# Decoder trunk: gated convolution, sparse ALiBi attention, gated recurrence, layer norms

A Trainium2 kernel in Tile, and a series of changes to it. Each change is traced through the code, then its result is given.

The trunk runs its layers in turn, and every dense product is three float32r matmuls over a high and a low part of each operand. In `prompt_attention` 64 steps `k` (8 channel blocks `c` times 8 row blocks `i`) each compute two heads' scores into `psS`, reduce and exponentiate them into a ring of four SBUF rows, transpose the rows in groups through `psT`, and accumulate the value product in `O2`. Projections (`job`), all but the first for later blocks, are interleaved through `psD`. Every piece of work is an entry of `Plan`, whose keys, together with `after`, give its dependencies: a reader waits for the key's last writer, a writer for the last writer and all readers since. `run` list-schedules the entries by readiness and due value and then calls them in that order, from which Tile derives the semaphores.

## The inputs

The reference program's inputs, by name, type and shape:

~~~text
x_prompt: float32 [1, 1024, 1024]
x_sample: float32 [8, 4, 1024]
cache_nsa_kv: float32 [1, 320, 128, 4, 2, 64]
cache_nsa_win: float32 [1, 8, 512, 2, 2, 64]
state_conv_a: float32 [2, 8, 2, 1024]
state_lru_h: float32 [1, 8, 1024]
state_lru_conv: float32 [1, 8, 3, 1024]
page_table: int32 [8, 32]
ln_g: float32 [4, 1024]
ln_b: float32 [4, 1024]
a_w_in: float32 [2, 1024, 4096]
a_conv_w: float32 [2, 3, 1024]
a_w_out: float32 [2, 1024, 1024]
b_w_in: float32 [1, 1024, 2864]
b_w_cmp: float32 [1, 2, 32, 2, 64]
b_w_out: float32 [1, 1024, 1024]
c_w_in: float32 [1, 1024, 2048]
c_conv_w: float32 [1, 4, 1024]
c_conv_b: float32 [1, 1024]
c_w_a: float32 [1, 4, 256, 256]
c_b_a: float32 [1, 1024]
c_w_x: float32 [1, 4, 256, 256]
c_b_x: float32 [1, 1024]
c_lam: float32 [1, 1024]
c_w_out: float32 [1, 1024, 1024]
~~~

## The kernel

This version passes the check below. Parts that the changes do not touch are left out, as marked.

~~~python
from contextlib import ExitStack
import numpy as np
import concourse.bass as bass
import concourse.tile as tile
from concourse import mybir
F32 = mybir.dt.float32
F32R = mybir.dt.float32r
I32 = mybir.dt.int32
AF = mybir.ActivationFunctionType
ALU = mybir.AluOpType
AX = mybir.AxisListType
PSUM = bass.MemoryType.PSUM
DRAM = bass.MemoryType.DRAM
P = 128
D = 1024
NCH = 8
TP = 1024
TS = 32
T = TP + TS
TC = 352
NB, NT = 8, 4
PAST = 4096
ALPHA = 8 ** 0.25
EPS = 1e-5
BIG = 1e33
LNW = 2112
# ... lines 27 to 73 left out
CST, COLS = shape_constants()
SLOPES = (np.float32(2.0) ** (np.float32(-8.0) * (np.arange(1, 17).astype(np.float32)) / np.float32(16))).astype(np.float32)
R_G, R_B, R_CA, R_CC, R_CB, R_BA, R_BX, R_LAM, R_SA, R_SC, R_H = 0, 4, 8, 14, 18, 19, 20, 21, 22, 54, 78
NROWS = 86
class Trunk:
    def __init__(self, ctx, tc, io):
        self.ctx, self.tc, self.nc, self.io = ctx, tc, tc.nc, io
    def pool(self, name, bufs, stack=None, **kw):
        return (stack or self.ctx).enter_context(self.tc.tile_pool(name=name, bufs=bufs, **kw))
    def setup(self):
        nc = self.nc
        self.cp = self.pool("const", 1)
        self.wp = self.pool("w", 3)
        self.bp = self.pool("big", 17)
        self.dp = self.pool("scratch", 1, space=DRAM)
        self.pre = {}
        self.idf = self.cp.tile([P, P], F32, name="idf")
        from concourse.masks import make_identity
        make_identity(nc, self.idf)
        self.ones_m = self.cp.tile([P, P], F32, name="ones_m")
        nc.vector.memset(self.ones_m, 1.0 / D)
    def work(self, stack, nws, ncc):
        self.nwork = getattr(self, "nwork", 0) + 1
        self.ws = self.pool(f"ws{self.nwork}", nws, stack) if nws else None
        self.cc = self.pool(f"c{self.nwork}", ncc, stack)
    def small(self, stack):
        self.nsmall = getattr(self, "nsmall", 0) + 1
        return self.pool(f"l{self.nsmall}", 1, stack)
    def xt(self, dt=F32R, w=LNW):
        return self.bp.tile([P, w], dt, name="x", tag="big")
    def big(self, dt=F32, w=LNW):
        return self.bp.tile([P, w], dt, name="big", tag="big")
    def wsl(self, w=1088, dt=F32):
        return self.ws.tile([P, w], dt, name="ws", tag="ws")
    def ct(self, w=512, dt=F32):
        return self.cc.tile([P, w], dt, name="c", tag="c")
    def cst(self, name, dst):
        a, b = COLS[name]
        self.nc.sync.dma_start(dst, self.io["cst"][:, a:b])
    def params(self, pm):
        nc, io = self.nc, self.io
        self.PT = self.cp.tile([P, NCH, NROWS], F32, name="PT")
# ... lines 116 to 125 left out
        for h in range(2):
            ps = pm.tile([P, 4, P], F32, name="aux", tag="aux")
# ... lines 128 to 131 left out
    def par(self, c, r):
        return self.PT[:, c, r:r + 1]
    def split(self, hi, lo, src, eng_hi="act", eng_lo="dve"):
        nc = self.nc
        if eng_hi == "act":
            nc.scalar.copy(hi, src)
        else:
            nc.vector.tensor_copy(hi, src)
        e = nc.vector if eng_lo == "dve" else nc.gpsimd
        e.tensor_sub(lo, src, hi.bitcast(F32))
    def get_w(self, key, fn):
        if key not in self.pre:
            self.pre[key] = fn()
        return self.pre.pop(key)
    def fetch(self, items):
        for key, fn in items:
            self.pre[key] = fn()
    def load_w(self, src, lo="dve", piece=None):
        nc = self.nc
        if piece is not None:
            w = self.wp.tile([P, LNW], F32R, name="w", tag="w")[:, 0:2048].rearrange("p (a k f) -> p a k f", a=2, k=8)
# ... lines 153 to 159 left out
        w = self.wp.tile([P, LNW], F32R, name="w", tag="w")[:, 0:2048].rearrange("p (a k f) -> p a k f", a=2, k=8)
        self.split(w[:, 0], w[:, 1], st, "act", lo)
        return w
    def dense(self, ps, w, X, j):
        for _ in self.dense_steps(ps, w, X, slice(j * TC, (j + 1) * TC)):
            pass
    def dense_steps(self, ps, w, X, sl):
        n = 0
        for k in range(NCH):
            xh, xl = X[k][:, 0, sl], X[k][:, 1, sl]
            for a, b in ((w[:, 0, k], xh), (w[:, 0, k], xl), (w[:, 1, k], xh)):
                self.nc.tensor.matmul(ps, a, b, start=n == 0, stop=n == 23)
                n += 1
            if k % 2:
                yield
    def view2(self, t):
        return t[:, 0:2 * T].rearrange("p (a n) -> p a n", a=2)
    def mm(self, pm):
        return pm.tile([P, 512], F32, name="mm", tag="mm")
    def aux(self, pm, dt=F32):
        return pm.tile([P, 512], dt, name="aux", tag="aux")
    def load_x(self, pm):
        nc, io = self.nc, self.io
        X = [self.view2(self.xt()) for _ in range(NCH)]
# ... lines 184 to 201 left out
    def out_phase(self, pm, wsrc, U, X, ln, lp, res=None, spill=None, final=None, nxt=()):
# ... lines 203 to 207 left out
        stat = lp.tile([P, 3, 24], F32, name="stat")
        W = {}
        order = [(c, j) for c in range(5) for j in range(3)] + [(c, j) for j in range(3) for c in (5, 6, 7)]
        PIECES = ((0, 0), (P, 0), (224, 32))
        def norm(j):
# ... lines 213 to 229 left out
            RB = []
# ... lines 231 to 288 left out
    def put_rows(self, pm, SC, n, dests):
        nc = self.nc
        rows = self.wsl(D)
        for h in range(2):
            ps = self.aux(pm)
            for k in range(4):
                nc.tensor.transpose(ps[0:n, k * P:(k + 1) * P], SC[:, 4 * h + k, 0:n], self.idf)
            nc.vector.tensor_copy(rows[0:n, h * 512:(h + 1) * 512], ps[0:n, :])
        for a, b, dst in dests:
            nc.sync.dma_start(dst, rows[a:b, 0:D])
    def layer_a(self, pm, a, X, lp, side=None):
# ... lines 300 to 302 left out
        U = [None] * NCH
        SC = lp.tile([P, NCH, 36], F32, name="SC")
# ... lines 305 to 356 left out
    def first_a(self, a):
        win = self.io["a_w_in"][a]
        return [(("a", a, w, 0), lambda w=w: self.load_w(win[:, w * D:w * D + P])) for w in (0, 2, 3)]
    def softplus(self, lp):
        nc = self.nc
        t = lp.tile([P, 12, NCH], F32, name="sp")
# ... lines 363 to 400 left out
    def layer_c(self, pm, X, lp):
# ... lines 402 to 404 left out
        SC = lp.tile([P, NCH, 36], F32, name="SC")
        sp, hb = self.softplus(lp)
        U = [None] * NCH
        def conv_in(n):
            ucs = []
            for c in (2 * n, 2 * n + 1):
                W = self.get_w(("c", c), lambda: self.load_w(win[:, c * P:(c + 1) * P]))
# ... lines 412 to 441 left out
        def gates(n, ucs):
# ... lines 443 to 445 left out
            wax = self.wp.tile([P, LNW], F32R, name="w", tag="w")[:, 0:2048].rearrange("p (a w k f) -> p a w k f", a=2, w=2, k=2)
            self.split(wax[:, 0], wax[:, 1], st, "act", "dve")
            h2 = self.big()[:, 0:2 * T].rearrange("p (a n) -> p a n", a=2)
            for i in range(2):
                c = 2 * n + i
                rr, ii = [], []
                for j in range(3):
                    sl = slice(j * TC, (j + 1) * TC)
                    for w, lst in ((0, rr), (1, ii)):
                        ps = self.mm(pm)[:, 0:TC]
                        m = 0
                        for k in range(2):
                            wh, wl = (wax[:, a, w, k, i * P:(i + 1) * P] for a in range(2))
                            uh, ul = (ucs[k][:, a, sl] for a in range(2))
                            for a, b in ((wh, uh), (wh, ul), (wl, uh)):
                                nc.tensor.matmul(ps, a, b, start=m == 0, stop=m == 5)
                                m += 1
# ... lines 463 to 491 left out
        def gate_out(n, h2):
            for i in range(2):
                c = 2 * n + i
                W = self.load_w(win[:, D + c * P:D + (c + 1) * P])
                u = self.view2(self.big(F32R))
                U[c] = u
                for j in range(3):
                    sl = slice(j * TC, (j + 1) * TC)
                    ps = self.mm(pm)[:, 0:TC]
                    self.dense(ps, W, X, j)
                    th = self.ct(TC)
                    nc.scalar.activation(th, ps, AF.Tanh, scale=0.5)
                    stt(out=th, in0=th, scalar=1.0, in1=ps, op0=ALU.add, op1=ALU.mult)
                    stt(out=th, in0=th, scalar=0.5, in1=h2[:, i, sl], op0=ALU.mult, op1=ALU.mult)
                    self.split(u[:, 0, sl], u[:, 1, sl], th, "act", "pool")
        prev = None
        for n in range(4):
# ... lines 509 to 517 left out
    def first_c(self):
        win = self.io["c_w_in"][0]
        return [(("c", c), lambda c=c: self.load_w(win[:, c * P:(c + 1) * P])) for c in (0, 1)]
# ... lines 521 to 544 left out
    def cache_setup(self):
        nc, io = self.nc, self.io
        self.raw = self.dp.tile([NB, P, 32, 256], F32, name="raw")
        self.kcd = self.dp.tile([P, NB, 256], F32, name="kcd")
        pt = self.cp.tile([P, NB], I32, name="pt")
# ... lines 550 to 552 left out
        ptf, ix = self.cp.tile([P, NB], F32, name="ptf"), self.cp.tile([P, NB], F32, name="ix")
        nc.vector.tensor_copy(ptf, pt)
        self.cst("idxb", ix)
        idf, idx = self.cp.tile([P, NB, 8], F32, name="idf8"), self.cp.tile([P, NB, 8], I32, name="idx8")
# ... lines 557 to 562 left out
    def compress_part(self, b0):
        nc, io = self.nc, self.io
        acc = self.wsl(1024).rearrange("p (b f) -> p b f", b=4)
        for jg in range(8):
# ... lines 567 to 570 left out
            for b in range(b0, b0 + 4):
                G = self.big()[:, 0:2048]
# ... lines 573 to 587 left out
    def kv_weights(self, half, k2):
        nc = self.nc
        c0, nw = D + 384 * half, 384 + 48 * half
        pool, tag = (self.wp, "w") if k2 < 3 else (self.bp, "big")
        w = pool.tile([P, LNW], F32R, name=tag, tag=tag)[:, 0:4 * nw].rearrange("p (a k f) -> p a k f", a=2, k=2)
        st = self.wsl(2 * nw).rearrange("p (k f) -> p k f", k=2)
        nc.sync.dma_start(st, self.io["b_w_in"][0][k2 * 256:(k2 + 1) * 256, c0:c0 + nw].rearrange("(k p) f -> p k f", p=P))
        self.split(w[:, 0], w[:, 1], st, "act", "dve")
        return w
    def first_b(self):
        win = self.io["b_w_in"][0]
        return [(("q", c), lambda c=c: self.load_w(win[:, c * P:(c + 1) * P])) for c in range(3)]
    def q_stack(self, q, ps, c, sl, n):
        nc = self.nc
        g = c // 4
        rh, rl = slice(64 * g, 64 * g + 64), slice(64 - 64 * g, 128 - 64 * g)
        for hl in range(2):
            sc = -0.125 / float(SLOPES[2 * c + hl])
            src = ps[64 * hl:64 * hl + 64, 0:n]
            nc.scalar.activation(q[rh, hl, sl], src, AF.Copy, scale=sc)
            nc.vector.scalar_tensor_tensor(out=q[rl, hl, sl], in0=src, scalar=sc, in1=q[rh, hl, sl].bitcast(F32), op0=ALU.mult, op1=ALU.subtract)
    def q_tile(self):
        return self.big(F32R)[:, 0:2048].rearrange("p (a n) -> p a n", a=2)
    def b_queries(self, pm, X, bs):
        nc = self.nc
        win = self.io["b_w_in"][0]
        QS = bs.tile([P, NCH, TS], F32, name="QS")
        q0 = self.q_tile()
        for c in range(NCH):
            W = self.get_w(("q", c), lambda: self.load_w(win[:, c * P:(c + 1) * P]))
            for j in range(3) if c == 0 else (3,):
                ps = self.mm(pm)[:, 0:TC]
                if j < 3:
                    self.dense(ps, W, X, j)
# ... lines 622 to 628 left out
    def b_project(self, pm, X, bs, ds, side):
        nc, io = self.nc, self.io
        K = [self.big(F32R).rearrange("p (g n) -> p g n", g=2) for _ in range(2)]
        KL = self.big(F32R).rearrange("p (b n) -> p b n", b=2)
        V = [self.big(F32R)[:, 0:2048].rearrange("p (g t f) -> p g t f", g=2, t=8) for _ in range(2)]
        VC = bs.tile([32, 2, P], F32R, name="VC")
        KN = ds.tile([P, 2, 2, TS], F32R, name="KN")
        VN = ds.tile([32, 2, 2, P], F32R, name="VN")
        G = bs.tile([P, 8, 48], F32, name="G")
        GS = ds.tile([P, 48], F32, name="GSm")
# ... lines 639 to 641 left out
        eb = ds.tile([P, 60], F32, name="eb")
        self.cst("eb", eb)
        m31 = ds.tile([P, 1], F32, name="m31")
# ... lines 645 to 650 left out
        def put_k(br, ps, g0, n):
            off = 32 if br == 0 else 0
            for g in range(2):
                kd = K[br]
                r0, r1 = slice(64 * g, 64 * g + 64), slice(64 - 64 * g, 128 - 64 * g)
                sl = slice(g0, g0 + n)
                nc.scalar.copy(kd[r0, g, sl], ps[r0, 0:n])
                nc.scalar.copy(kd[r1, g, sl], ps[r0, 0:n])
                nc.vector.tensor_sub(KL[r0, br, sl], ps[r0, 0:n], kd[r0, g, sl].bitcast(F32))
        for half in range(2):
            nw = 384 + 48 * half
            Wk = [self.get_w(("kv", half, k2), lambda: self.kv_weights(half, k2)) for k2 in range(4)]
            if half == 0:
                pc = self.aux(pm)[0:32, 0:256]
            for g4 in range(3):
                tts = range(4 * g4, min(4 * g4 + 4, 9))
                kn = []
                for tt in tts:
                    t0 = tt * P if tt < 8 else T - P
                    ps = self.mm(pm)[:, 0:nw]
                    n = 0
                    for k in range(NCH):
# ... lines 673 to 678 left out
                    kv = self.ct(nw)
                    if half == 0:
                        nc.scalar.copy(kv, ps)
                    else:
# ... lines 683 to 688 left out
                    if tt < 8:
                        if half == 0:
                            nc.sync.dma_start(rows_p[t0:t0 + P, 0:384], kv)
                            pr = self.ct(256)
# ... lines 693 to 701 left out
                    else:
                        smp = kv[96:128]
                        if half == 0:
                            nc.sync.dma_start(rows_s[:, 0:384], smp)
                        else:
# ... lines 707 to 713 left out
                    kn.append(kv)
                kc0 = 256 if half == 0 else 128
                br = half
                off = 32 if br == 0 else 0
                ps = self.aux(pm)
# ... lines 719 to 722 left out
                else:
                    self.split(KN[:, br, 0], KN[:, br, 1], ps[:, 96:128], "act", "dve")
            if half == 0:
                kc = self.ct(256)
                nc.vector.tensor_copy(kc[0:32], pc)
# ... lines 728 to 733 left out
    def scores(self, ps, QB, ks, pr, n):
        m = 0
        for s in range(2):
            kh, kl = ks[s]
            for a, k in ((0, kh), (0, kl), (1, kh)):
                self.nc.tensor.matmul(ps[:, 0:n], QB[:, a, 2 * pr + s], k, start=m == 0, stop=m == 5)
                m += 1
    def decode_gates(self, pm, B, bs):
        nc = self.nc
        ghm = bs.tile([P, 16], F32, name="ghm")
# ... lines 744 to 746 left out
        gm = bs.tile([32, 48], F32, name="gm")
        nc.vector.tensor_copy(gm, B["GS"][96:128])
        GR = bs.tile([P, 4, 3], F32, name="GR")
# ... lines 750 to 762 left out
    def decode_prepare(self, pm, QS, bs):
        nc, io = self.nc, self.io
        ts = nc.vector.tensor_scalar
        srow = bs.tile([P, 1], F32, name="srow")
# ... lines 767 to 769 left out
        QB = self.big(F32R)[:, 0:2048].rearrange("p (a b m) -> p a b m", a=2, b=NB)
# ... lines 771 to 786 left out
        PC, DM = pcd[:, 0], pcd[:, 1]
        st = bs.tile([P, 4, 24], F32, name="dst")
# ... lines 789 to 819 left out
    def decode_scores(self, pm, B, bs, pr, out):
        nc, io, Dc = self.nc, self.io, self.Dc
        QB, GR, KN = Dc["QB"], Dc["GR"], B["KN"]
        st = bs.tile([P, 32], F32, name="st", tag="st", bufs=2)
        SN = bs.tile([P, 96], F32, name="SN", tag="SN", bufs=2)
# ... lines 825 to 827 left out
        def keys(srcs):
            k = self.wp.tile([P, LNW], F32R, name="w", tag="w")[:, 0:2048].rearrange("p (s a n) -> p s a n", s=2, a=2)
            for s in range(2):
                tp = self.aux(pm)
                for i in range(4):
                    nc.tensor.transpose(tp[:, i * P:(i + 1) * P], srcs[s][i], self.idf)
                self.split(k[:, s, 0], k[:, s, 1], tp, "act", "dve")
            return [(k[:, s, 0], k[:, s, 1]) for s in range(2)]
        S = [self.xt(F32)[:, 0:2048].rearrange("p (g f) -> p g f", g=4) for _ in range(2)]
# ... lines 837 to 847 left out
        self.cst("wb", wb)
        ps = self.mm(pm)
        self.scores(ps, QB, ks, pr, 512)
        SW = self.ct(512)
        nc.vector.tensor_tensor_reduce(out=SW, in0=ps, in1=wb, scale=1.0, scalar=st[:, 9:10], op0=ALU.add, op1=ALU.min, accum_out=st[:, 10:11])
        yield
        for jg in range(8):
# ... lines 855 to 860 left out
            for i in range(4):
                nc.gpsimd.tensor_scalar(bj[:, i], Dc["DM"][:, pr], -float(4 * jg + i), Dc["srow"], op0=ALU.add, op1=ALU.mult)
            ps = self.mm(pm)
            self.scores(ps, QB, ks, pr, 512)
            nc.vector.tensor_tensor_reduce(out=S[jg // 4][:, jg % 4], in0=ps, in1=bj.rearrange("p j n -> p (j n)"), scale=1.0, scalar=3e38,
# ... lines 866 to 889 left out
    def decode_values(self, pm, B, bs, pr, A, OS):
        nc, Dc = self.nc, self.Dc
        VN = B["VN"]
        S, SN, SW, wr = A["S"], A["SN"], A["SW"], A["wr"]
        fold = bs.tile([P, 64], F32, name="fold", tag="fold", bufs=1)
        self.cst("fold", fold)
        O = [pm.tile([P, 512], F32, name="oo", tag="oo")[:, 0:256] for _ in range(2)]
        cnt = [0, 0]
        total = 32 + 1 + 4 + 2
        def pv(ws, vs, n=P):
            k = len(ws)
            tp = self.aux(pm)
            for i, w in enumerate(ws):
                nc.tensor.transpose(tp[0:n, i * P:(i + 1) * P], w, self.idf)
            pt = self.wsl(1024, F32R)[:, 0:k * 256].rearrange("p (i s a r) -> p i s a r", i=k, s=2, a=2)
            src = tp[0:n, 0:k * P].rearrange("p (i s r) -> p i s r", i=k, s=2)
            nc.scalar.copy(pt[0:n, :, :, 0, :], src)
            nc.vector.tensor_sub(pt[0:n, :, :, 1, :], src, pt[0:n, :, :, 0, :].bitcast(F32))
            for i in range(k):
                for s in range(2):
                    nc.tensor.matmul(O[s], pt[0:n, i, s].rearrange("p a r -> p (a r)"), vs[s][i], start=cnt[s] == 0, stop=cnt[s] == total - 1)
                    cnt[s] += 1
        def vsplit(src):
            out = [[], []]
            for s in range(2):
                v = self.wsl(1024, F32R).rearrange("p (j a f) -> p j a f", j=4, a=2)
                self.split(v[:, :, 0], v[:, :, 1], src[:, s], "act" if s else "dve", "pool")
                out[s] = [v[:, i].rearrange("p a f -> p (a f)") for i in range(4)]
            return out
# ... lines 919 to 953 left out
    def decode(self, pm, B, bs, OS):
        prev = None
        for pr in range(5):
            A = {}
            sg = self.decode_scores(pm, B, bs, pr, A) if pr < 4 else iter(())
            vg = self.decode_values(pm, B, bs, pr - 1, prev, OS) if prev is not None else iter(())
            while True:
                a, b = next(sg, 0), next(vg, 0)
                if a == 0 and b == 0:
                    break
            prev = A
    def prompt_attention(self, ctx, B, X, q0, OS, ud, bs):
        nc = self.nc
        K, KL, V, VC, G = B["K"], B["KL"], B["V"], B["VC"], B["G"]
        win = self.io["b_w_in"][0]
        psS = self.pool("psS", 2, ctx, space=PSUM)
        psT = self.pool("psT", 2, ctx, space=PSUM)
        psO = self.pool("psO", 1, ctx, space=PSUM)
        psD = self.pool("psD", 1, ctx, space=PSUM)
        zd = self.dp.tile([NCH, P, T], F32, name="zd")
        pp = self.pool("att", 1, ctx)
        C0, W0, S0 = 0, 60, 60 + 320
        NPOS = S0 + 1024
        slot = [self.big(), self.big(), self.wp.tile([P, LNW], F32, name="w", tag="w")]
        posm = slot[0][:, 0:NPOS]
        self.cst("posm", posm)
        ring = [t[:, 0:1696] for t in slot[1:]] + [pp.tile([P, 1696], F32, name=f"pr{i}") for i in range(2)]
        rest = [slot[0][:, NPOS + i * TC:NPOS + (i + 1) * TC] for i in range(2)] + [t[:, 1696:1696 + TC] for t in slot[1:]]
        rest.append(pp.tile([P, TC], F32, name="prest"))
        NR, NHL = 4, 4
        ofs, wst, tht = rest[0:2], rest[2:4], rest[4]
        zt = pp.tile([P, 2 * P], F32, name="zt")
        Q = {0: q0}
        O2 = psO.tile([P, 512], F32, name="O")[:, 0:256]
        plan = Plan(OFF)
        add = plan.add
        cnt = {"A": 0, "T": 0, "HL": 0, "wst": 0}
        def nxt(k, n):
            cnt[k] += 1
            return (k, (cnt[k] - 1) % n)
        mmc = lambda n: max(n, 128) / 2.4 + 3
        ttr_last = {}
        def smax(t, h, i):
            g, hl, c = h // 8, h % 2, h // 2
            S = ring[t % NR]
            kr = slice(64 * g, 64 * g + 64)
            n = (i + 1) * P
            W = min(n, 640)
            w0 = n - W
            sl = float(SLOPES[h])
            x = {}
            def mm(o, br, a, b):
                q = Q[c]
                nc.tensor.matmul(o, q[:, hl, i * P:(i + 1) * P], K[br][:, g, a:b], start=True, stop=False)
                nc.tensor.matmul(o, q[kr, hl, i * P:(i + 1) * P], KL[kr, br, a:b], start=False, stop=True)
# ... lines 1009 to 1012 left out
            def fa():
                A = x["A"] = psS.tile([P, 2, 512], F32, name="A")
                if not wide:
                    mm(A[:, 0, 0:n + 32], 0, 0, n + 32)
                else:
                    mm(A[:, 0, 0:c0 + w], 0, 32 - c0, 32 + w)
                    mm(A[:, 1, 0:w], 0, 32 + w, 32 + n)
            def fb():
                A = x["B"] = psS.tile([P, 2, 512], F32, name="A")
                if W <= 512:
                    mm(A[:, 0, 0:W], 1, w0, n)
                else:
                    mm(A[:, 0, 0:320], 1, w0, w0 + 320)
                    mm(A[:, 1, 0:320], 1, w0 + 320, n)
                if c0 == 0:
                    mm(A[:, 0, 320:352], 0, 0, 32)
            def ttr(o, a, b, k):
                nc.vector.tensor_tensor_reduce(out=o, in0=a, in1=b, scale=sl, scalar=3e38, op0=ALU.add, op1=ALU.min, accum_out=x["st"][:, k:k + 1])
            def tcmp(a):
                ttr(S[:, 0:32], a, posm[:, C0 + 28 - 4 * i:C0 + 60 - 4 * i], 0)
            def ta():
                A = x["A"]
                x["st"] = bs.tile([P, 9], F32, name="ast", tag="ast", bufs=NR)
# ... lines 1036 to 1043 left out
            def tb():
                A = x["B"]
                if not c0:
                    tcmp(A[:, 0, 320:352])
                if W <= 512:
                    ttr(S[:, 1056:1056 + W], A[:, 0, 0:W], pos, 2)
                else:
                    ttr(S[:, 1056:1696].rearrange("p (a b) -> p a b", a=2), A[:, :, 0:320],
                        slot[0][:, W0:W0 + 2048].rearrange("p (a b) -> p a b", a=2)[:, :, 0:320], 2)
            def fin(k, a, m):
                st = x["st"]
                nc.scalar.activation(S[:, a:a + m], S[:, a:a + m], AF.Exp, bias=st[:, k:k + 1], scale=-1.0, accum_out=st[:, 3 + k:4 + k])
            def norm(k, a, m):
                st = x["st"]
                nc.gpsimd.tensor_scalar(S[:, a:a + m], S[:, a:a + m], G[:, i, 16 * k + h:16 * k + h + 1], st[:, 6 + k:7 + k], op0=ALU.mult, op1=ALU.mult)
            s = t % NR
            pc, ps, pw = ("S", s, 0), ("S", s, 1), ("S", s, 2)
            ka, kb = nxt("A", 2), nxt("A", 2)
            add("A", "PE", 2 * (n + c0) / 2.4 + 12, t, fa, r=[("Q", c)], w=[ka])
            ttr_last[t] = add("ta", "DVE", n / .96 + 77 + (110 if c0 else 0), t, ta, r=[ka], w=[ps] + ([pc] if c0 else []))
            add("B", "PE", 2 * (W + 32 - c0) / 2.4 + 12, t, fb, r=[("Q", c)], w=[kb])
            add("tb", "DVE", W / .96 + 77 + (0 if c0 else 110), t, tb, r=[kb], w=[pw] + ([] if c0 else [pc]))
            add("e1", "ACT", n * .833 + 280, t, lambda: fin(1, 32, n), w=[ps])
            add("e2", "ACT", W * .833 + 280 + 306, t, lambda: (fin(0, 0, 32), fin(2, 1056, W)), w=[pc, pw])
            add("r", "DVE", 90, t, lambda: nc.vector.reciprocal(x["st"][:, 6:9], x["st"][:, 3:6]), r=[ps, pc, pw], w=[("st", s)])
            add("n0", "POOL", 354, t, lambda: norm(0, 0, 32), r=[("st", s)], w=[pc])
            add("n1", "POOL", n * .833 + 327, t, lambda: norm(1, 32, n), r=[("st", s)], w=[ps])
            add("n2", "POOL", W * .833 + 327, t, lambda: norm(2, 1056, W), r=[("st", s)], w=[pw])
        def pv(k, c, i):
            g = c // 4
            blocks = [(0, 0)] + [(1, kb) for kb in range(i + 1)] + [(2, kb) for kb in range(max(0, i - 4), i + 1)]
            slots = [(ty, kb, hl) for ty, kb in blocks for hl in range(2)]
            groups = [slots[a:a + 4] for a in range(0, len(slots), 4)]
            Ss = [ring[(2 * k + q) % NR] for q in range(2)]
            O = O2
            total = len(slots)
            done = [0]
            def tr(x, grp):
                tp = x["tp"] = psT.tile([P, 512], F32, name="T")
                for b, (ty, kb, hl) in enumerate(grp):
                    S = Ss[hl]
                    o = (0, 32 + kb * P, 1056 + kb * P - max(0, (i + 1) * P - 640))[ty]
                    nc.tensor.transpose(tp[:, b * P:(b + 1) * P], S[:, o:o + P], self.idf)
            def hi(x, n):
                x["H"] = self.ct(512, F32R)
                nc.scalar.copy(x["H"][:, 0:n], x["tp"][:, 0:n])
            def lo(x, n):
                x["L"] = self.ct(512, F32R)
                nc.vector.tensor_sub(x["L"][:, 0:n], x["tp"][:, 0:n], x["H"][:, 0:n].bitcast(F32))
            def mm(x, grp):
                for y in range(0, len(grp), 2):
                    ty, kb, _ = grp[y]
                    kk = 32 if ty == 0 else P
                    v = VC[:, g] if ty == 0 else V[ty - 1][:, g, kb]
                    for M in (x["H"], x["L"]):
                        nc.tensor.matmul(O, v[0:kk], M[0:kk, y * P:(y + 2) * P], start=done[0] == 0, stop=done[0] == total - 1)
                        done[0] += 1
            d0 = 2 * k
            for y, grp in enumerate(groups):
                x = {}
                n = len(grp) * P
                d = d0 + PVB * y / len(groups)
                keys = set()
                for ty, kb, hl in grp:
                    keys.add(("S", (2 * k + hl) % NR, ty))
                    if ty == 0:
                        keys.add(("S", (2 * k + hl) % NR, 1))
                kt, kh = nxt("T", 2), nxt("HL", NHL)
                add("T", "PE", 109 * len(grp), d, lambda x=x, grp=grp: tr(x, grp), r=sorted(keys), w=[kt])
                add("H", "ACT", n * .833 + 55, d, lambda x=x, n=n: hi(x, n), r=[kt], w=[kh])
                add("L", "DVE", n / .96 + 70, d, lambda x=x, n=n: lo(x, n), r=[kt], w=[kh])
                add("M", "PE", 109 * len(grp), d, lambda x=x, grp=grp: mm(x, grp), r=[kh], w=[("O", 0)])
            dn = d0 + PVB
            of = ofs[k % 2]
            hh, o = of[:, 0:P].bitcast(F32R), of[:, P:256]
            ll = o.bitcast(F32R)
            def half():
                for hl in range(2):
                    nc.scalar.copy(of[64 * hl:64 * hl + 64, 0:P], O[64:128, hl * P:(hl + 1) * P])
            def adds():
                for hl in range(2):
                    rs = slice(64 * hl, 64 * hl + 64)
                    nc.vector.tensor_add(o[rs], O[0:64, hl * P:(hl + 1) * P], of[rs, 0:P])
            ko, kp = ("of", k % 2), ("zp", k % 2)
            z = zt[:, k % 2 * P:(k % 2 + 1) * P]
            add("half", "ACT", 320, dn, half, r=[("O", 0)], w=[ko])
            add("adds", "DVE", 404, dn, adds, r=[("O", 0)], w=[ko])
            add("zin", "DMA", 2200, dn, lambda: nc.sync.dma_start(z, zd[c][:, i * P:(i + 1) * P]), r=[("zd", c)], w=[kp])
            emit_u(c, i * P, P, o, z, hh, ll, dn, ko, kp, lambda: of[:, 0:256].rearrange("p (a n) -> p a n", a=2))
        def emit_u(c, t0, n, o, z, hi, lo, due, ko, kz, src):
            add("um", "POOL", 2.1 * n + 150, due, lambda: nc.gpsimd.tensor_mul(o, o, z), r=[kz], w=[ko])
            add("uh", "ACT", n * .833 + 55, due, lambda: nc.scalar.copy(hi, o), w=[ko])
            add("ul", "POOL", 2.1 * n + 150, due, lambda: nc.gpsimd.tensor_sub(lo, o, hi.bitcast(F32)), w=[ko])
            add("uo", "DMA", 2200, due, lambda: nc.sync.dma_start(ud[c][:, :, t0:t0 + n].bitcast(F32), src()), r=[ko])
        jobs = [("z", 0)] + [x for c in range(1, NCH) for x in (("q", c), ("z", c))]
        nf = 12 * len(jobs)
        def job(k, ty, c):
            col = (1840 if ty == "z" else 0) + c * P
            w = {}
            due = lambda s: (12 * k + s) * FSPAN / nf
            def gate(d):
                t = int(d - FAHEAD)
                return [ttr_last[t]] if t in ttr_last else []
            def alloc():
                w["t"] = self.wp.tile([P, LNW], F32R, name="w", tag="w")[:, 0:2048].rearrange("p (a k f) -> p a k f", a=2, k=8)
            for i in range(4):
                kp = nxt("wst", 2)
                st = wst[kp[1]][:, 0:256].rearrange("p (k f) -> p k f", k=2)
                d = due(-12 + 3 * i)
                src = win[256 * i:256 * i + 256, col:col + P].rearrange("(k p) f -> p k f", p=P)
                def h(i=i, st=st):
                    if i == 0:
                        alloc()
                    nc.scalar.copy(w["t"][:, 0, 2 * i:2 * i + 2], st)
                def l(i=i, st=st):
                    x = w["t"]
                    nc.gpsimd.tensor_sub(x[:, 1, 2 * i:2 * i + 2], st, x[:, 0, 2 * i:2 * i + 2].bitcast(F32))
                add("Wd", "DMA", 2500, d, lambda st=st, src=src: nc.sync.dma_start(st, src), w=[kp], after=gate(d - 3))
                add("Wh", "ACT", 270, d, h, r=[kp], w=[("W", k % 2)])
                add("Wl", "POOL", 690, d, l, r=[kp], w=[("W", k % 2)])
            if ty == "q":
                Q[c] = None
            for j in range(3):
                x = {}
                sl = slice(j * TC, (j + 1) * TC)
                def quarter(a, x=x, sl=sl):
                    if a == 0:
                        x["ps"] = psD.tile([P, 512], F32, name="D")[:, 0:TC]
                        x["g"] = self.dense_steps(x["ps"], w["t"], X, sl)
                    next(x["g"], None)
                for a in range(4):
                    d = due(4 * j + a)
                    add("F", "PE", 895, d, lambda a=a, q=quarter: q(a), r=[("W", k % 2)], w=[("D", 0)], after=gate(d))
                d = due(4 * j + 4)
                if ty == "q":
# ... lines 1179 to 1182 left out
                    for hl in range(2):
                        sc = -0.125 / float(SLOPES[2 * c + hl])
                        def qh(j=j, hl=hl, sc=sc, x=x, n=n, cs=cs):
                            if j == 0 and hl == 0:
                                Q[c] = self.q_tile()
                            nc.scalar.activation(Q[c][rh, hl, cs], x["ps"][64 * hl:64 * hl + 64, 0:n], AF.Copy, scale=sc)
                        def ql(hl=hl, sc=sc, x=x, n=n, cs=cs):
                            q = Q[c]
                            nc.vector.scalar_tensor_tensor(out=q[rl, hl, cs], in0=x["ps"][64 * hl:64 * hl + 64, 0:n], scalar=sc,
                                                           in1=q[rh, hl, cs].bitcast(F32), op0=ALU.mult, op1=ALU.subtract)
                        add("qh", "ACT", 350, d, qh, r=[("D", 0)], w=[("Q", c, j, hl)] + ([("Qt", c % 2)] if j == 0 and hl == 0 else []))
                        add("ql", "DVE", 440, d, ql, r=[("D", 0), ("Q", c, j, hl)], w=[("Q", c)])
                else:
                    kp, th = "th", tht
                    def zl(x=x, th=th):
                        nc.vector.scalar_tensor_tensor(out=th, in0=th, scalar=1.0, in1=x["ps"], op0=ALU.add, op1=ALU.mult)
                    add("zt", "ACT", 344, d, lambda x=x, th=th: nc.scalar.activation(th, x["ps"], AF.Tanh, scale=0.5), r=[("D", 0)], w=[kp])
                    add("zl", "DVE", 440, d, zl, r=[("D", 0)], w=[kp])
                    add("zo", "DMA", 2200, d, lambda th=th, sl=sl: nc.sync.dma_start(zd[c][:, sl], th), r=[kp], w=[("zd", c)])
                    if j == 2:
                        us = bs.tile([P, 2, TS], F32R, name="us", tag=f"us{c % 2}", bufs=1)
                        emit_u(c, TP, TS, OS[:, c], th[:, 320:352], us[:, 0], us[:, 1], d, ("us", c % 2), kp, lambda: us.bitcast(F32))
        jobs_done = 0
        for k, (c, i) in enumerate([(c, i) for c in range(NCH) for i in range(8)]):
            def need(n):
                nonlocal jobs_done
                while jobs_done < n:
                    job(jobs_done, *jobs[jobs_done])
                    jobs_done += 1
            need(2 * c)
            for hl in range(2):
                smax(2 * k + hl, 2 * c + hl, i)
            need(2 * c + 1)
            pv(k, c, i)
        E = mybir.EngineType
        with self.tc.manual_schedule(engines={E.PE, E.Activation, E.DVE, E.Pool}):
            plan.run()
    def layer_b(self, X, stack, bs):
        nc = self.nc
        ud = self.dp.tile([NCH, P, 2, T], F32R, name="ud")
        OS = bs.tile([P, NCH, TS], F32, name="OS")
        side = self.compress_part(4)
        with ExitStack() as c1:
            ds = self.small(c1)
            with ExitStack() as c2:
                self.work(c2, 3, 8)
                pm = Banks(self.pool("pm_b", 1, c2, space=PSUM), {"mm": 5, "aux": 3})
                QS, q0 = self.b_queries(pm, X, ds)
                B = self.b_project(pm, X, bs, ds, side)
                for _ in side:
                    pass
                for _ in self.decode_prepare(pm, QS, ds):
                    pass
                self.decode_gates(pm, B, ds)
            with ExitStack() as c2:
                self.work(c2, 4, 5)
                pm = Banks(self.pool("pm_d", 1, c2, space=PSUM), {"mm": 2, "aux": 4, "oo": 2})
                self.decode(pm, B, ds, OS)
        X = [self.view2(self.xt()) for _ in range(NCH)]
        for c in range(NCH):
            nc.sync.dma_start(X[c].bitcast(F32), self.xs[c].bitcast(F32))
        with ExitStack() as c2:
            self.work(c2, 0, 8)
            self.prompt_attention(c2, B, X, q0, OS, ud, bs)
        self.work(stack, 3, 8)
        U = []
        for c in range(NCH):
            u = self.view2(self.big(F32R))
            nc.sync.dma_start(u.bitcast(F32), ud[c].bitcast(F32))
            U.append(u)
        return U
PVB, FSPAN, FAHEAD = 1.8, 120, 6
OFF = {"A": -.5, "ta": -.3, "B": .2, "tb": 2.3, "e1": .5, "e2": .5, "r": 0, "n0": .5, "n1": .7, "n2": .8, "T": 2.4, "H": 1.1, "L": 2, "M": 3.7,
       "half": 2.9, "adds": 2.7, "zin": 1.3, "um": 3.2, "uh": 5.5, "ul": 2.7, "uo": 5, "Wd": -1, "Wh": .2, "F": -1.5, "qh": -3.8, "ql": .1, "zl": 2.6}
class Plan:
    LAT = {("PE", "ACT"): 200, ("PE", "DVE"): 205, ("ACT", "DVE"): 141, ("ACT", "POOL"): 159, ("ACT", "PE"): 150,
           ("DVE", "ACT"): 192, ("DVE", "PE"): 275, ("DVE", "POOL"): 157, ("POOL", "PE"): 180, ("POOL", "DVE"): 150, ("POOL", "ACT"): 75}
    def __init__(self, off):
        self.off = off
        self.ops, self.wr, self.rd = [], {}, {}
    def add(self, kind, eng, cost, due, fn, r=(), w=(), after=()):
        n = len(self.ops)
        deps = set(after)
        for k in r:
            if k in self.wr:
                deps.add(self.wr[k])
        for k in w:
            if k in self.wr:
                deps.add(self.wr[k])
            deps.update(self.rd.get(k, ()))
        for k in r:
            self.rd.setdefault(k, []).append(n)
        for k in w:
            self.wr[k], self.rd[k] = n, []
        self.ops.append([eng, cost, due + self.off.get(kind, 0.0), fn, sorted(deps)])
        return n
    def run(self):
        ops = self.ops
        out = [[] for _ in ops]
        left = [len(o[4]) for o in ops]
        ready = [0.0] * len(ops)
        for i, o in enumerate(ops):
            for d in o[4]:
                out[d].append(i)
        avail = {e: [] for e in ("PE", "ACT", "DVE", "POOL", "DMA")}
        free = {e: 0.0 for e in avail}
        for i, o in enumerate(ops):
            if not left[i]:
                avail[o[0]].append(i)
        order = []
        while True:
            best = None
            for e, lst in avail.items():
                if not lst:
                    continue
                f = free[e]
                s = max(f, min(ready[i] for i in lst))
                i = min((i for i in lst if ready[i] <= s), key=lambda i: (ops[i][2], i))
                if best is None or s < best[0]:
                    best = (s, e, i)
            if best is None:
                break
            s, e, i = best
            avail[e].remove(i)
            end = s + ops[i][1]
            free[e] = s + 60 if e == "DMA" else end
            order.append(i)
            for k in out[i]:
                ke = ops[k][0]
                lat = 0 if ke == e and e != "DMA" else self.LAT.get((e, ke), 150)
                ready[k] = max(ready[k], end + lat)
                left[k] -= 1
                if not left[k]:
                    avail[ke].append(k)
        assert len(order) == len(ops)
        for i in order:
            ops[i][3]()
        return max(free.values())
class Banks:
    def __init__(self, pool, bufs):
        self.pool, self.bufs = pool, bufs
    def tile(self, shape, dtype, name, tag):
        return self.pool.tile(shape, dtype, name=name, tag=tag, bufs=self.bufs[tag])
def trunk(ctx, tc, io, layers="ABCA"):
    k = Trunk(ctx, tc, io)
    k.setup()
    def banks(stack, name):
        return Banks(k.pool(name, 1, stack, space=PSUM), {"mm": 5, "aux": 3})
    done = len(layers)
    fin = layers[-1]
    xd = k.dp.tile([NCH, P, T], F32, name="xd")
    k.xs = k.dp.tile([NCH, P, 2, T], F32R, name="xs")
    with ExitStack() as c1:
        lp = k.small(c1)
        k.work(c1, 5, 7)
        pm = banks(c1, "pm_0")
        X = k.load_x(pm)
# ... lines 1340 to 1344 left out
        if layers[0] == "A":
            U = k.layer_a(pm, 0, X, lp, side)
# ... lines 1347 to 1349 left out
            k.out_phase(pm, io["a_w_out"][0], U, X, 0, lp, final=k.make_final(pm) if last else None,
                        spill=xd if "B" in layers else None, nxt=k.first_b() if "B" in layers else ())
            if last:
                return
# ... lines 1354 to 1356 left out
    if "B" in layers:
        with ExitStack() as c1:
            lp = k.small(c1)
            U = k.layer_b(X, c1, lp)
            pm = banks(c1, "pm_1")
            X = [k.view2(k.xt()) for _ in range(NCH)]
            last = fin == "B"
            k.out_phase(pm, io["b_w_out"][0], U, X, 1, lp, res=xd, final=k.make_final(pm) if last else None, nxt=() if last else k.first_c())
            if last:
                return
    if "C" in layers:
        with ExitStack() as c1:
            lp = k.small(c1)
            k.work(c1, 4, 9)
            pm = banks(c1, "pm_2")
            U = k.layer_c(pm, X, lp)
            last = fin == "C"
            k.out_phase(pm, io["c_w_out"][0], U, X, 2, lp, final=k.make_final(pm) if last else None, nxt=() if last else k.first_a(1))
            if last:
                return
    with ExitStack() as c1:
        lp = k.small(c1)
        k.work(c1, 4, 9)
        pm = banks(c1, "pm_3")
        U = k.layer_a(pm, 1, X, lp)
        k.out_phase(pm, io["a_w_out"][1], U, X, 3, lp, final=k.make_final(pm))
_INS = ["x_prompt", "x_sample", "cache_nsa_kv", "cache_nsa_win", "state_conv_a", "state_lru_h", "state_lru_conv", "page_table",
        "ln_g", "ln_b", "a_w_in", "a_conv_w", "a_w_out", "b_w_in", "b_w_cmp", "b_w_out",
        "c_w_in", "c_conv_w", "c_conv_b", "c_w_a", "c_b_a", "c_w_x", "c_b_x", "c_lam", "c_w_out"]
_OUTS = [("y_prompt", (1, 1024, 1024)), ("y_sample", (8, 4, 1024)), ("conv_a_prompt", (2, 1, 2, 1024)), ("conv_a_sample", (2, 8, 2, 1024)),
# ... lines 1387 to 1390 left out
def kernel(**inputs):
# ... lines 1392 to 1395 left out
    for name in _INS:
        a = np.ascontiguousarray(inputs[name])
        arrays[f"in_{name}"] = a
        io[name] = nc.dram_tensor(f"in_{name}", a.shape, mybir.dt.from_np(a.dtype), kind="ExternalInput").ap()
    arrays["in_cst"] = CST
    io["cst"] = nc.dram_tensor("in_cst", CST.shape, F32, kind="ExternalInput").ap()
    for name, shape in _OUTS:
        io["o_" + name] = nc.dram_tensor(f"out_{name}", shape, F32, kind="ExternalOutput").ap()
# ... lines 1404 to 1409 left out
~~~

## The check

Each version is built for the chip and then run in the instruction-level simulator with its race detector on. The run must end, and the outputs must be finite and agree with the reference within bounds. A version can fail by a data race (a PSUM bank conflict among them), a semaphore race, a deadlock, NaN or inf, wrong values, a read of memory that it has not written, or a refusal by the build. The simulator fills memory that was never written with NaN and refuses most reads of bytes that still belong to an earlier tile. Tile gives a tile its slot at its first write; tiles of one tag take their slots in the order in which the code first writes them, while other ready work may be reordered; a deadlock over slots is found when the kernel is built.

## Change 1, to the kernel above

~~~diff
--- before.py
+++ after.py
@@ -980,14 +980,13 @@
         ring = [t[:, 0:1696] for t in slot[1:]] + [pp.tile([P, 1696], F32, name=f"pr{i}") for i in range(2)]
         rest = [slot[0][:, NPOS + i * TC:NPOS + (i + 1) * TC] for i in range(2)] + [t[:, 1696:1696 + TC] for t in slot[1:]]
         rest.append(pp.tile([P, TC], F32, name="prest"))
-        NR, NHL = 4, 4
-        ofs, wst, tht = rest[0:2], rest[2:4], rest[4]
-        zt = pp.tile([P, 2 * P], F32, name="zt")
+        NR, NHL, NP = 4, 4, 3
+        ofs, pieces = rest[0:2], rest[2:]
         Q = {0: q0}
-        O2 = psO.tile([P, 512], F32, name="O")[:, 0:256]
+        O2 = psO.tile([P, 2, 256], F32, name="O")
         plan = Plan(OFF)
         add = plan.add
-        cnt = {"A": 0, "T": 0, "HL": 0, "wst": 0}
+        cnt = {"A": 0, "T": 0, "HL": 0, "piece": 0}
         def nxt(k, n):
             cnt[k] += 1
             return (k, (cnt[k] - 1) % n)
@@ -1075,7 +1074,7 @@
             slots = [(ty, kb, hl) for ty, kb in blocks for hl in range(2)]
             groups = [slots[a:a + 4] for a in range(0, len(slots), 4)]
             Ss = [ring[(2 * k + q) % NR] for q in range(2)]
-            O = O2
+            O = O2[:, k % 2]
             total = len(slots)
             done = [0]
             def tr(x, grp):
@@ -1112,7 +1111,7 @@
                 add("T", "PE", 109 * len(grp), d, lambda x=x, grp=grp: tr(x, grp), r=sorted(keys), w=[kt])
                 add("H", "ACT", n * .833 + 55, d, lambda x=x, n=n: hi(x, n), r=[kt], w=[kh])
                 add("L", "DVE", n / .96 + 70, d, lambda x=x, n=n: lo(x, n), r=[kt], w=[kh])
-                add("M", "PE", 109 * len(grp), d, lambda x=x, grp=grp: mm(x, grp), r=[kh], w=[("O", 0)])
+                add("M", "PE", 109 * len(grp), d, lambda x=x, grp=grp: mm(x, grp), r=[kh], w=[("O", k % 2)])
             dn = d0 + PVB
             of = ofs[k % 2]
             hh, o = of[:, 0:P].bitcast(F32R), of[:, P:256]
@@ -1124,10 +1123,10 @@
                 for hl in range(2):
                     rs = slice(64 * hl, 64 * hl + 64)
                     nc.vector.tensor_add(o[rs], O[0:64, hl * P:(hl + 1) * P], of[rs, 0:P])
-            ko, kp = ("of", k % 2), ("zp", k % 2)
-            z = zt[:, k % 2 * P:(k % 2 + 1) * P]
-            add("half", "ACT", 320, dn, half, r=[("O", 0)], w=[ko])
-            add("adds", "DVE", 404, dn, adds, r=[("O", 0)], w=[ko])
+            ko, kp = ("of", k % 2), nxt("piece", NP)
+            z = pieces[kp[1]][:, 0:P]
+            add("half", "ACT", 320, dn, half, r=[("O", k % 2)], w=[ko])
+            add("adds", "DVE", 404, dn, adds, r=[("O", k % 2)], w=[ko])
             add("zin", "DMA", 2200, dn, lambda: nc.sync.dma_start(z, zd[c][:, i * P:(i + 1) * P]), r=[("zd", c)], w=[kp])
             emit_u(c, i * P, P, o, z, hh, ll, dn, ko, kp, lambda: of[:, 0:256].rearrange("p (a n) -> p a n", a=2))
         def emit_u(c, t0, n, o, z, hi, lo, due, ko, kz, src):
@@ -1147,8 +1146,8 @@
             def alloc():
                 w["t"] = self.wp.tile([P, LNW], F32R, name="w", tag="w")[:, 0:2048].rearrange("p (a k f) -> p a k f", a=2, k=8)
             for i in range(4):
-                kp = nxt("wst", 2)
-                st = wst[kp[1]][:, 0:256].rearrange("p (k f) -> p k f", k=2)
+                kp = nxt("piece", NP)
+                st = pieces[kp[1]][:, 0:256].rearrange("p (k f) -> p k f", k=2)
                 d = due(-12 + 3 * i)
                 src = win[256 * i:256 * i + 256, col:col + P].rearrange("(k p) f -> p k f", p=P)
                 def h(i=i, st=st):
@@ -1193,7 +1192,8 @@
                         add("qh", "ACT", 350, d, qh, r=[("D", 0)], w=[("Q", c, j, hl)] + ([("Qt", c % 2)] if j == 0 and hl == 0 else []))
                         add("ql", "DVE", 440, d, ql, r=[("D", 0), ("Q", c, j, hl)], w=[("Q", c)])
                 else:
-                    kp, th = "th", tht
+                    kp = nxt("piece", NP)
+                    th = pieces[kp[1]]
                     def zl(x=x, th=th):
                         nc.vector.scalar_tensor_tensor(out=th, in0=th, scalar=1.0, in1=x["ps"], op0=ALU.add, op1=ALU.mult)
                     add("zt", "ACT", 344, d, lambda x=x, th=th: nc.scalar.activation(th, x["ps"], AF.Tanh, scale=0.5), r=[("D", 0)], w=[kp])
@@ -1242,7 +1242,7 @@
         for c in range(NCH):
             nc.sync.dma_start(X[c].bitcast(F32), self.xs[c].bitcast(F32))
         with ExitStack() as c2:
-            self.work(c2, 0, 8)
+            self.work(c2, 0, 9)
             self.prompt_attention(c2, B, X, q0, OS, ud, bs)
         self.work(stack, 3, 8)
         U = []
@@ -1251,12 +1251,12 @@
             nc.sync.dma_start(u.bitcast(F32), ud[c].bitcast(F32))
             U.append(u)
         return U
-PVB, FSPAN, FAHEAD = 1.8, 120, 6
-OFF = {"A": -.5, "ta": -.3, "B": .2, "tb": 2.3, "e1": .5, "e2": .5, "r": 0, "n0": .5, "n1": .7, "n2": .8, "T": 2.4, "H": 1.1, "L": 2, "M": 3.7,
-       "half": 2.9, "adds": 2.7, "zin": 1.3, "um": 3.2, "uh": 5.5, "ul": 2.7, "uo": 5, "Wd": -1, "Wh": .2, "F": -1.5, "qh": -3.8, "ql": .1, "zl": 2.6}
+PVB, FSPAN, FAHEAD = 1.6, 120, 6
+OFF = {"ta": .1, "B": .3, "tb": .4, "e1": .5, "e2": .6, "r": .7, "n0": .7, "n1": .7, "n2": .8, "T": 2.2, "H": 2.2, "L": 2.2, "M": 2.7,
+       "half": 2.7, "adds": 2.7, "zin": 1.7, "um": 2.7, "uh": 2.7, "ul": 2.7, "uo": 2.7, "Wd": -1}
 class Plan:
-    LAT = {("PE", "ACT"): 200, ("PE", "DVE"): 205, ("ACT", "DVE"): 141, ("ACT", "POOL"): 159, ("ACT", "PE"): 150,
-           ("DVE", "ACT"): 192, ("DVE", "PE"): 275, ("DVE", "POOL"): 157, ("POOL", "PE"): 180, ("POOL", "DVE"): 150, ("POOL", "ACT"): 75}
+    LAT = {("PE", "ACT"): 200, ("PE", "DVE"): 200, ("PE", "POOL"): 200, ("ACT", "DVE"): 140, ("ACT", "POOL"): 90, ("ACT", "PE"): 150,
+           ("DVE", "ACT"): 190, ("DVE", "PE"): 290, ("DVE", "POOL"): 130, ("POOL", "PE"): 180, ("POOL", "DVE"): 120, ("POOL", "ACT"): 120}
     def __init__(self, off):
         self.off = off
         self.ops, self.wr, self.rd = [], {}, {}
~~~

The change splits `O2` into two halves keyed `("O", k % 2)`, rotates `z`, weight staging and `th` through three shared `pieces`, adds a ninth `c` buffer, and retunes the planner's constants. Two things are to be checked: whether every `start=True` in one half of `O2` is issued with no group open in the other half, and whether each `pieces` slot keeps its contents until its last reader.

`O2 = psO.tile([P, 2, 256], F32, name="O")` fills one 2 KiB bank. The Trainium skill (PSUM) says that a first-in-group matmul clears the written bits of the whole bank and leaves data alone, so the groups must not interleave. `M` of k is due from 2k + 2.7 to under 2k + 4.3, the first of k+1 at 2k + 4.7, and `run` takes the lowest due among ready entries. Readiness agrees: `r` and `n0` to `n2` become ready and due for k's rows before those of k+1, `T`, `H` and `L` pass groups in order through `kt` and `kh`, and the first `M` of k waits for `half` and `adds` of k-2, that of k+1 for those of k-1. PSUM writes land in issue order, so each start finds the other half closed, its sum intact.

`nxt("piece", NP)` yields the key and the index of `pieces[kp[1]]` together, over three entries of 352 columns. `Wh` and `Wl` read what `Wd` wrote, `um` reads what `zin` wrote, `zo` and the sample `um` read `th`. `add` hands the slot's next writer every one of these readers, so contents last until then.

Verdict: it passes the check.

Result: the version passed the check.

## Change 2, on top of change 1

This one passes the check and is taken as given; a later change starts from it.

~~~diff
--- before.py
+++ after.py
@@ -980,13 +980,14 @@
         ring = [t[:, 0:1696] for t in slot[1:]] + [pp.tile([P, 1696], F32, name=f"pr{i}") for i in range(2)]
         rest = [slot[0][:, NPOS + i * TC:NPOS + (i + 1) * TC] for i in range(2)] + [t[:, 1696:1696 + TC] for t in slot[1:]]
         rest.append(pp.tile([P, TC], F32, name="prest"))
-        NR, NHL, NP = 4, 4, 3
-        ofs, pieces = rest[0:2], rest[2:]
+        NR, NHL = 4, 4
+        ofs, wst, tht = rest[0:2], rest[2:4], rest[4]
+        zt = pp.tile([P, 2 * P], F32, name="zt")
         Q = {0: q0}
         O2 = psO.tile([P, 2, 256], F32, name="O")
         plan = Plan(OFF)
         add = plan.add
-        cnt = {"A": 0, "T": 0, "HL": 0, "piece": 0}
+        cnt = {"A": 0, "T": 0, "HL": 0, "wst": 0}
         def nxt(k, n):
             cnt[k] += 1
             return (k, (cnt[k] - 1) % n)
@@ -1123,8 +1124,8 @@
                 for hl in range(2):
                     rs = slice(64 * hl, 64 * hl + 64)
                     nc.vector.tensor_add(o[rs], O[0:64, hl * P:(hl + 1) * P], of[rs, 0:P])
-            ko, kp = ("of", k % 2), nxt("piece", NP)
-            z = pieces[kp[1]][:, 0:P]
+            ko, kp = ("of", k % 2), ("zp", k % 2)
+            z = zt[:, k % 2 * P:(k % 2 + 1) * P]
             add("half", "ACT", 320, dn, half, r=[("O", k % 2)], w=[ko])
             add("adds", "DVE", 404, dn, adds, r=[("O", k % 2)], w=[ko])
             add("zin", "DMA", 2200, dn, lambda: nc.sync.dma_start(z, zd[c][:, i * P:(i + 1) * P]), r=[("zd", c)], w=[kp])
@@ -1146,8 +1147,8 @@
             def alloc():
                 w["t"] = self.wp.tile([P, LNW], F32R, name="w", tag="w")[:, 0:2048].rearrange("p (a k f) -> p a k f", a=2, k=8)
             for i in range(4):
-                kp = nxt("piece", NP)
-                st = pieces[kp[1]][:, 0:256].rearrange("p (k f) -> p k f", k=2)
+                kp = nxt("wst", 2)
+                st = wst[kp[1]][:, 0:256].rearrange("p (k f) -> p k f", k=2)
                 d = due(-12 + 3 * i)
                 src = win[256 * i:256 * i + 256, col:col + P].rearrange("(k p) f -> p k f", p=P)
                 def h(i=i, st=st):
@@ -1192,8 +1193,7 @@
                         add("qh", "ACT", 350, d, qh, r=[("D", 0)], w=[("Q", c, j, hl)] + ([("Qt", c % 2)] if j == 0 and hl == 0 else []))
                         add("ql", "DVE", 440, d, ql, r=[("D", 0), ("Q", c, j, hl)], w=[("Q", c)])
                 else:
-                    kp = nxt("piece", NP)
-                    th = pieces[kp[1]]
+                    kp, th = "th", tht
                     def zl(x=x, th=th):
                         nc.vector.scalar_tensor_tensor(out=th, in0=th, scalar=1.0, in1=x["ps"], op0=ALU.add, op1=ALU.mult)
                     add("zt", "ACT", 344, d, lambda x=x, th=th: nc.scalar.activation(th, x["ps"], AF.Tanh, scale=0.5), r=[("D", 0)], w=[kp])
@@ -1216,7 +1216,7 @@
             pv(k, c, i)
         E = mybir.EngineType
         with self.tc.manual_schedule(engines={E.PE, E.Activation, E.DVE, E.Pool}):
-            plan.run()
+            print("planned", plan.run())
     def layer_b(self, X, stack, bs):
         nc = self.nc
         ud = self.dp.tile([NCH, P, 2, T], F32R, name="ud")
~~~

## Change 3, to the kernel above

~~~diff
--- before.py
+++ after.py
@@ -1126,8 +1126,8 @@
                     nc.vector.tensor_add(o[rs], O[0:64, hl * P:(hl + 1) * P], of[rs, 0:P])
             ko, kp = ("of", k % 2), ("zp", k % 2)
             z = zt[:, k % 2 * P:(k % 2 + 1) * P]
-            add("half", "ACT", 320, dn, half, r=[("O", 0)], w=[ko])
-            add("adds", "DVE", 404, dn, adds, r=[("O", 0)], w=[ko])
+            add("half", "ACT", 320, dn, half, r=[("O", k % 2)], w=[ko])
+            add("adds", "DVE", 404, dn, adds, r=[("O", k % 2)], w=[ko])
             add("zin", "DMA", 2200, dn, lambda: nc.sync.dma_start(z, zd[c][:, i * P:(i + 1) * P]), r=[("zd", c)], w=[kp])
             emit_u(c, i * P, P, o, z, hh, ll, dn, ko, kp, lambda: of[:, 0:256].rearrange("p (a n) -> p a n", a=2))
         def emit_u(c, t0, n, o, z, hi, lo, due, ko, kz, src):
~~~

The change makes `half` and `adds` declare their read of the accumulator as `("O", k % 2)`, while `M` still declares its write as `("O", 0)` and `O2` stays a single region. Two things are to be checked: whether `half` and `adds` of every `k` are emitted after the last `M` of that `k`, and whether the next `start=True` into `O2` is emitted after both have read it.

`M` of every k writes ("O", 0). For odd k `half` reads ("O", 1), a key that no `add` call writes, so `if k in self.wr` adds no dependency. For k = 1 its written key ("of", 1) has no earlier user either, and its dependency list is empty. It enters `avail` on ACT ready at 0, alone: `e1`, `H`, `Wh` and `zt` each wait for another engine.

`run` looks at PE first and takes `A` of t = 0, which moves PE's free time past 0. The next lowest start is ACT at 0, so `half` of k = 1 is the second entry emitted. No `M` has run, and it copies `O[64:128, hl * P:(hl + 1) * P]` from a bank never written as `O2`; `pm_d` had used all 8 banks (2 + 4 + 2).

The second place holds after even k. After odd k the next start has no edge from `half` and `adds` and may overwrite a sum still to be read, but any `M` comes later in the plan than that second entry.

Verdict: it reads memory that it has not written, or goes out of bounds.

Result: the version read memory that it had not written, or went out of bounds.

~~~text
RuntimeError: Attempt to read data for psum tensor O_8693 (id: 386) accessed memory that's potentially conflicting with
  - oo_8392 (line 1325, 
~~~

## Change 4, on top of change 1

~~~diff
--- before.py
+++ after.py
@@ -1111,7 +1111,7 @@
                 add("T", "PE", 109 * len(grp), d, lambda x=x, grp=grp: tr(x, grp), r=sorted(keys), w=[kt])
                 add("H", "ACT", n * .833 + 55, d, lambda x=x, n=n: hi(x, n), r=[kt], w=[kh])
                 add("L", "DVE", n / .96 + 70, d, lambda x=x, n=n: lo(x, n), r=[kt], w=[kh])
-                add("M", "PE", 109 * len(grp), d, lambda x=x, grp=grp: mm(x, grp), r=[kh], w=[("O", k % 2)])
+                add("M", "PE", 109 * len(grp), d, lambda x=x, grp=grp: mm(x, grp), r=[kh], w=[("O", 0)])
             dn = d0 + PVB
             of = ofs[k % 2]
             hh, o = of[:, 0:P].bitcast(F32R), of[:, P:256]
@@ -1216,7 +1216,7 @@
             pv(k, c, i)
         E = mybir.EngineType
         with self.tc.manual_schedule(engines={E.PE, E.Activation, E.DVE, E.Pool}):
-            plan.run()
+            print("planned", plan.run())
     def layer_b(self, X, stack, bs):
         nc = self.nc
         ud = self.dp.tile([NCH, P, 2, T], F32R, name="ud")
~~~

The change makes every `M` declare its write as `("O", 0)`, while `half` and `adds` still read `("O", k % 2)` from the two halves of `O2`, and prints the plan's length. Two things are to be checked: whether each `M` that reopens a half of `O2` follows the reads of its previous sum, and whether `half` and `adds` of every `k` follow that `k`'s last `M`.

All `M` entries write ("O", 0), so they form one chain in order of k. For even k `half` and `adds` read ("O", 0); the first `M` of k+1 collects both as readers, and the `M` that reopens half 0 at k+2 stands behind it. For odd k they read ("O", 1), which has no writer, so the `M` that reopens half 1 carries no edge from them. Half 1 is unprotected there, first at k = 3.

The second place is met sooner. `half` of k = 1 finds no entry for ("O", 1) in `self.wr`, and ("of", 1) is fresh, so its dependency list is empty. At time 0 `run` takes `A` of t = 0 on PE, then this `half`, the only ACT entry without predecessors.

The first `M` still needs scores, exponentials, `T`, `H` and `L`. The copy therefore reads `O[64:128, hl * P:(hl + 1) * P]` in columns 256 to 511 of `O2` before any matmul has written them, from bytes that earlier PSUM tiles used.

Verdict: it reads memory that it has not written, or goes out of bounds.

Result: the version read memory that it had not written, or went out of bounds.

~~~text
RuntimeError: Attempt to read data for psum tensor O_8692 (id: 386) accessed memory that's potentially conflicting with
  - aux_5770 (line 1325, 
~~~

## Change 5, on top of change 2

~~~diff
--- before.py
+++ after.py
@@ -1126,8 +1126,8 @@
                     nc.vector.tensor_add(o[rs], O[0:64, hl * P:(hl + 1) * P], of[rs, 0:P])
             ko, kp = ("of", k % 2), ("zp", k % 2)
             z = zt[:, k % 2 * P:(k % 2 + 1) * P]
-            add("half", "ACT", 320, dn, half, r=[("O", k % 2)], w=[ko])
-            add("adds", "DVE", 404, dn, adds, r=[("O", k % 2)], w=[ko])
+            add("half", "ACT", 320, dn, half, r=[("O", 0)], w=[ko])
+            add("adds", "DVE", 404, dn, adds, r=[("O", 0)], w=[ko])
             add("zin", "DMA", 2200, dn, lambda: nc.sync.dma_start(z, zd[c][:, i * P:(i + 1) * P]), r=[("zd", c)], w=[kp])
             emit_u(c, i * P, P, o, z, hh, ll, dn, ko, kp, lambda: of[:, 0:256].rearrange("p (a n) -> p a n", a=2))
         def emit_u(c, t0, n, o, z, hi, lo, due, ko, kz, src):
~~~

The change makes `half` and `adds` declare their read as `("O", 0)` for every `k`, while `M` still writes `("O", k % 2)` into the two halves of `O2`. Two things are to be checked: whether `half` and `adds` of each `k` are emitted after the last `M` of that same `k`, and whether each `M` reopening a half of `O2` follows the reads of that half's previous sum.

For k = 1 `M` writes ("O", 1), while `half` reads ("O", 0), whose last writer at that `add` is the last `M` of k = 0. ("of", 1) is fresh, so this `half` is ready 200 after that `M`, with no edge from its own group. The first `M` of k = 1, the first writer of `O2[:, 1]`, has its own chain: `T` waits for `n1` of t = 3, then come `T` 436, `H` 482 and `L` 603 with 200, 140 and 290 between them.

On PE that `M`, due 4.7, also yields to the first four `F` quarters of job ("z", 0), due 0 to 2 and 895 each. While they hold PE, ACT reaches `half`, due 6.3, ahead of `e1` of t = 6 at 6.5. It copies from half 1 of `O2` before any matmul has written there.

At the second place half 0 is safe, since its readers are on ("O", 0). For half 1, `M` of k = 3 has no direct edge from `half` and `adds` of k = 1; it follows them only through the first `M` of k = 2, which waits for both, and the `kh` slot that `M` frees.

Verdict: it reads memory that it has not written, or goes out of bounds.

Result: the version read memory that it had not written, or went out of bounds.

~~~text
RuntimeError: Attempt to read data for psum tensor O_8693 (id: 386) accessed memory that's potentially conflicting with
  - aux_5770 (line 1325, 
~~~
